# A change to a kernel

A Trainium2 kernel in Tile. Each change is traced through the code before it is run; then its result is given, and at the end why.

## The inputs

From the reference program:

~~~python
D_MODEL = 2048
BATCH = 1
SEQ = 256
DEPTH = 1
POOL_WIDTH = D_MODEL // 2
POOL_WINDOWS = (2, 4, 8, 16)
N_POOL_GROUPS = len(POOL_WINDOWS)
POOL_GROUP = POOL_WIDTH // N_POOL_GROUPS
N_Q_HEADS = 16
N_KV_HEADS = 4
GROUP = N_Q_HEADS // N_KV_HEADS
HEAD_DIM = D_MODEL // N_Q_HEADS
NSA_WIDTH = N_Q_HEADS * HEAD_DIM
KV_WIDTH = N_KV_HEADS * HEAD_DIM
CMP_BLOCK = 32
CMP_STRIDE = 16
CMP_HIDDEN = 2 * HEAD_DIM
SEL_BLOCK = 64
N_SEL = 16
WINDOW = 512
Q_BLOCK = 128
ROPE_THETA = 10000.0
EPS = 1e-6
NEG = -1e30
FORCE = 1e6
N_BRANCHES = 2
IN_SPLITS = (POOL_WIDTH, POOL_WIDTH, NSA_WIDTH, KV_WIDTH, KV_WIDTH, KV_WIDTH, KV_WIDTH,
             KV_WIDTH, KV_WIDTH, NSA_WIDTH, 3 * N_Q_HEADS)
D_IN = sum(IN_SPLITS)
kernel_name = "hybrid_pool_nsa_gated_block"
_drawn_inputs = setup_inputs
def setup_inputs(seed: int = 0) -> dict:
    key = jax.random.key(seed)
    ks = jax.random.split(key, 20)
    f32 = jnp.float32
    nrm = lambda k, shape, fan: jax.random.normal(k, shape, f32) * (fan ** -0.5)
    L = DEPTH
    return {
        "x": jax.random.normal(ks[0], (BATCH, SEQ, D_MODEL), f32),
        "norm_w": 1.0 + 0.05 * jax.random.normal(ks[1], (L, D_MODEL), f32),
        "w_in": nrm(ks[2], (L, D_MODEL, D_IN), D_MODEL),
        "pool_mix": nrm(ks[3], (L, N_POOL_GROUPS, POOL_GROUP, POOL_GROUP), POOL_GROUP),
        "pool_scale": 1.0 + 0.1 * jax.random.normal(ks[4], (L, POOL_WIDTH), f32),
        "cmp_pe_k": 0.1 * jax.random.normal(ks[5], (L, CMP_BLOCK, HEAD_DIM), f32),
        "cmp_w1_k": nrm(ks[6], (L, CMP_BLOCK, HEAD_DIM, CMP_HIDDEN), CMP_BLOCK * HEAD_DIM),
        "cmp_w2_k": nrm(ks[7], (L, CMP_HIDDEN, HEAD_DIM), CMP_HIDDEN),
        "cmp_pe_v": 0.1 * jax.random.normal(ks[8], (L, CMP_BLOCK, HEAD_DIM), f32),
        "cmp_w1_v": nrm(ks[9], (L, CMP_BLOCK, HEAD_DIM, CMP_HIDDEN), CMP_BLOCK * HEAD_DIM),
        "cmp_w2_v": nrm(ks[10], (L, CMP_HIDDEN, HEAD_DIM), CMP_HIDDEN),
        "w_pool_out": nrm(ks[11], (L, POOL_WIDTH, D_MODEL), POOL_WIDTH),
        "w_nsa_out": nrm(ks[12], (L, NSA_WIDTH, D_MODEL), NSA_WIDTH),
        "w_merge": nrm(ks[13], (L, D_MODEL, N_BRANCHES * D_MODEL), D_MODEL),
        "b_merge": 0.01 * jax.random.normal(ks[14], (L, N_BRANCHES * D_MODEL), f32),
        "w_out": nrm(ks[15], (L, D_MODEL, D_MODEL), D_MODEL),
        "final_norm_w": 1.0 + 0.05 * jax.random.normal(ks[16], (D_MODEL,), f32),
    }
def setup_inputs(seed=0):
    import zlib
    import numpy as np
    out = dict(_drawn_inputs(seed))
    spreads = {}
    factors = {'cmp_pe_k': 8.0,
     'cmp_w1_k': 3.357,
     'cmp_w2_k': 3.213,
     'cmp_pe_v': 7.552,
     'b_merge': 47.565}
    for name, (base, spread) in spreads.items():
        noise = np.random.default_rng([zlib.crc32(name.encode()), seed]).standard_normal(out[name].shape)
        drawn = base * np.exp(spread * noise) if base else spread * noise
        out[name] = __import__('jax').numpy.asarray(drawn.astype(out[name].dtype))
    for name, factor in factors.items():
        out[name] = (out[name] * factor).astype(out[name].dtype)
    return out
~~~

## The kernel

This version passes the check below.

~~~python
import math
from collections import deque
import numpy as np
import concourse.bass as bass
import concourse.bacc as bacc
import concourse.tile as tile
from concourse import mybir
from concourse.bass_utils import run_bass_kernel_spmd
F32 = mybir.dt.float32
F32R = mybir.dt.float32r
BF16 = mybir.dt.bfloat16
AF = mybir.ActivationFunctionType
OP = mybir.AluOpType
AX = mybir.AxisListType
PSUM = bass.MemoryType.PSUM
D = 2048
S = 256
KT = D // 128
PW = 1024
NQ, NKV, GRP, HD = 16, 4, 4, 128
KVW = NKV * HD
CB, CS, CH = 32, 16, 256
NCMP = (S - CB) // CS + 1
WINDOWS = (2, 4, 8, 16)
EPS = 1e-6
NEG = -1e30
SCALE = HD ** -0.5
NBR = 3 * NQ
U0 = 0
GP0 = U0 + PW
Q0 = GP0 + PW
KC0 = Q0 + D
VC0 = KC0 + KVW
KS0 = VC0 + KVW
VS0 = KS0 + KVW
KW0 = VS0 + KVW
VW0 = KW0 + KVW
GN0 = VW0 + KVW
GB0 = GN0 + D
PCOLS = list(range(U0, U0 + PW)) + list(range(GP0, GP0 + PW)) + list(range(GB0, GB0 + NBR))
PCH = [(0, 420), (420, 840), (840, 1260), (1260, 1680), (1680, 2096)]
CONST = {}
_off = 0
for _n, _w in (("ident", 128), ("m0", 272), ("m1", 272), ("cos", 128), ("sin", 256), ("inval", 1),
               ("pair", 2), ("ccos", 64), ("csin", 128), ("psc", 8), ("pek", 32), ("pev", 32),
               ("w2k", 256), ("w2v", 256)):
    CONST[_n] = (_off, _off + _w)
    _off += _w
NCONST = _off + (_off % 2)
NB = 1056
def tables():
    half = HD // 2
    inv = (10000.0 ** (-np.arange(half, dtype=np.float64) / half)).astype(np.float32)
    def rot(pos):
        ang = (pos.astype(np.float32)[:, None] * inv[None, :]).astype(np.float64)
        return np.cos(ang).astype(np.float32), np.sin(ang).astype(np.float32)
    t = {}
    t["ident"] = np.eye(128, dtype=np.float32)
    q = np.arange(128)
    causal = np.where(q[None, :] <= q[:, None], 0.0, NEG).astype(np.float32)
    n = np.arange(16)
    end = n * CS + CB - 1
    cm = [np.where((end[None, :] <= (i * 128 + q)[:, None]) & (n < NCMP)[None, :], 0.0, NEG).astype(np.float32)
          for i in range(2)]
    t["m0"] = np.concatenate([cm[0], causal, causal], 1)
    t["m1"] = np.concatenate([cm[1], np.zeros((128, 256), np.float32)], 1)
    c, s = rot(np.arange(S))
    t["cos"] = np.concatenate([c[:128], c[128:]], 1)
    t["sin"] = np.concatenate([-s[:128], s[:128], -s[128:], s[128:]], 1)
    t["inval"] = (q < CB - 1).astype(np.float32)[:, None]
    rows = np.arange(128)
    g = (rows % 32) // 16
    t["pair"] = np.stack([g == 0, g == 1], 1).astype(np.float32)
    c, s = rot(np.arange(NCMP) * CS + CB - 1)
    c, s = np.repeat(c, NKV, 0), np.repeat(s, NKV, 0)
    pad = np.zeros((128 - NCMP * NKV, half), np.float32)
    t["ccos"] = np.concatenate([c, pad], 0)
    t["csin"] = np.concatenate([np.concatenate([-s, s], 1), np.concatenate([pad, pad], 1)], 0)
    tt = np.arange(S)
    band = np.zeros((128, 4, 384), np.float32)
    icnt = np.zeros((4, S), np.float32)
    for gi, w in enumerate(WINDOWS):
        cnt = np.minimum(tt + 1, w).astype(np.float32)
        m = ((tt[:, None] <= tt[None, :]) & (tt[:, None] > tt[None, :] - w)).astype(np.float32)
        m -= np.diag(cnt)
        band[:, gi, :256] = m[:128]
        band[:, gi, 256:] = m[128:, 128:]
        icnt[gi] = 1.0 / cnt
    t["band"] = band.reshape(128, 1536)
    t["icnt"] = np.ascontiguousarray(np.broadcast_to(icnt.reshape(1, 1024), (128, 1024)))
    return t
class Unit:
    def __init__(self, n, mm=None, pre=None, post=None):
        self.n, self.mm, self.pre, self.post = n, mm, pre, post
        self.off = 0
def units_of(kind, i):
    if kind == "mix":
        return 2
    return 4 if kind == "po" else 8
def chunk(kind, i=0):
    return [(kind, i, j) for j in range(units_of(kind, i))]
def plan():
    seq = []
    for two in zip(chunk("p", 0), chunk("p", 1)):
        seq += two
    for c in (("p", 2), ("mix", 0), ("p", 3), ("p", 4), ("kc", 0), ("vc", 0)):
        seq += chunk(*c)
    for w, pair in (("w1k", ("ks", "kw")), ("w1v", ("vs", "vw"))):
        big = chunk(pair[0]) + chunk(pair[1])
        for j, u in enumerate(chunk(w)):
            seq += big[2 * j:2 * j + 2] + [u]
    for i in range(4):
        for kind in ("gn", "q", "m", "po"):
            seq += chunk(kind, i)
    for c in (("m", 4), ("m", 5), ("no", 0), ("no", 1), ("m", 6), ("no", 2), ("m", 7), ("no", 3)):
        seq += chunk(*c)
    for i in range(4):
        seq += chunk("wo", i)
    return seq
KVCOL = {"kc": KC0, "vc": VC0, "ks": KS0, "kw": KW0, "vs": VS0, "vw": VW0}
def columns(kind, i):
    if kind == "p":
        return PCOLS[PCH[i][0]:PCH[i][1]]
    if kind in KVCOL:
        return slice(KVCOL[kind], KVCOL[kind] + KVW)
    if kind == "q":
        return slice(Q0 + i * 512, Q0 + i * 512 + 512)
    if kind == "gn":
        return slice(GN0 + i * 512, GN0 + i * 512 + 512)
    return slice(i * 512, i * 512 + 512)
def width(kind, i):
    return PCH[i][1] - PCH[i][0] if kind == "p" else 512
SOURCE = {"m": "w_merge", "po": "w_pool_out", "no": "w_nsa_out", "wo": "w_out"}
def pack_weights(a):
    packed = {}
    for kind, i, j in plan():
        if j:
            continue
        if kind == "mix":
            m = a["pool_mix"].reshape(4, 2, 128, 256).transpose(2, 0, 1, 3).reshape(128, 2, 1024)
            w = m.transpose(1, 0, 2)
        elif kind in ("w1k", "w1v"):
            w = a["cmp_w1_k" if kind == "w1k" else "cmp_w1_v"].reshape(2, 8, 2, 128, CH).transpose(1, 3, 2, 0, 4)
        else:
            w = a[SOURCE.get(kind, "w_in")]
            w = w.reshape(w.shape[-2], w.shape[-1])[:, columns(kind, i)]
            w = w.reshape(w.shape[0] // 256, 2, 128, -1).transpose(0, 2, 1, 3)
        packed[kind, i] = np.ascontiguousarray(w).reshape(w.shape[0], -1)
    return np.concatenate([packed[kind, i][j] for kind, i, j in plan()])
def body(nc, tc, d, out):
    wts, xT, xn, cst, bic, nwt, bmr, fnw = (d[k] for k in ("wts", "xT", "xn", "cst", "bic", "nwt", "bmr", "fnw"))
    sb = tc.alloc_tile_pool(name="sb", bufs=1)
    cp = tc.alloc_tile_pool(name="cp", bufs=1)
    pp = tc.alloc_tile_pool(name="pp", bufs=1, space=PSUM)
    def blk(dt, name):
        return sb.tile([128, NB], dt, tag="B", bufs=NBLK, name=name)
    def half(dt, name):
        return sb.tile([128, 512], dt, tag="H", bufs=NHALF, name=name)
    def small(cols, name, bufs=4):
        return sb.tile([128, cols], F32, tag=f"s{cols}", bufs=bufs, name=name)
    def psum(tag, name):
        return pp.tile([128, 512], F32, tag=tag, bufs={"P": 4, "S": 2, "T": 2}[tag], name=name)
    mm, act, dve, pool = nc.tensor.matmul, nc.scalar.activation, nc.vector, nc.gpsimd
    def split(hi, lo, src, scale=None, eng=None):
        if scale is None:
            act(hi, src, AF.Copy)
            (eng or dve).tensor_tensor(lo, src, hi.bitcast(F32), op=OP.subtract)
        else:
            act(hi, src, AF.Copy, scale=scale)
            dve.scalar_tensor_tensor(lo, src, scale, hi.bitcast(F32), op0=OP.mult, op1=OP.subtract)
    def split4(parts, srcs):
        for (hi, lo), x in zip(parts, srcs):
            act(hi, x, AF.Copy)
        for (hi, lo), x in zip(parts, srcs):
            dve.tensor_tensor(lo, x, hi.bitcast(F32), op=OP.subtract)
    def mm3(o, ah, al, bh, bl, start, stop):
        mm(o, ah, bh, start=start, stop=False)
        mm(o, ah, bl, start=False, stop=False)
        mm(o, al, bh, start=False, stop=stop)
    nw = cp.tile([128, KT], F32, name="nw")
    ct = cp.tile([128, NCONST], F32, name="ct")
    def C(name):
        a, b = CONST[name]
        return ct[:, a:b]
    rstd = cp.tile([128, 2], F32, name="rstd")
    cosr = cp.tile([128, 2, 64], F32, name="cosr")
    sinr = cp.tile([128, 2, 2, 64], F32, name="sinr")
    gates = cp.tile([128, NQ, 2, 3], F32, name="gates")
    ss2 = cp.tile([128, 2, 5], F32, name="ss2")
    lanes = {k: deque() for k in "eacdb"}
    def later(lane, gen):
        lanes[lane].append(gen)
    def advance():
        for qd in lanes.values():
            if qd:
                try:
                    next(qd[0])
                except StopIteration:
                    qd.popleft()
    def rsqrt(r, v):
        t = small(2, "rt")[:, :v.shape[1]]
        act(r, v, AF.Sqrt)
        dve.reciprocal(r, r)
        dve.tensor_tensor(t, r, r, op=OP.mult)
        dve.tensor_tensor(t, t, v, op=OP.mult)
        dve.tensor_scalar(t, t, -0.5, 1.5, op0=OP.mult, op1=OP.add)
        return t
    xh, xl = [], []
    def x_piece(j):
        st = half(F32, f"xs{j}")
        if j == 0:
            nc.scalar.dma_start(nw, nwt)
            nc.scalar.dma_start(st[:, :256], xT[j][:, :256])
            unit_load(0, 0)
            nc.sync.dma_start(st[:, 256:], xT[j][:, 256:])
            unit_load(0, 1)
        else:
            nc.sync.dma_start(st, xT[j])
        if j % 2 == 0:
            xh.append(blk(F32R, f"xh{j}"))
            xl.append(blk(F32R, f"xl{j}"))
        return st
    def x_split(j, st, k):
        kt = 2 * j + k
        o = (kt % 4) * 256
        split(xh[kt // 4][:, o:o + 256], xl[kt // 4][:, o:o + 256], st[:, k * 256:k * 256 + 256],
              scale=nw[:, kt:kt + 1])
    def xs(kt, tok):
        o = (kt % 4) * 256 + tok * 128
        return xh[kt // 4][:, o:o + 128], xl[kt // 4][:, o:o + 128]
    sq = cp.tile([128, 512], F32, name="sq")
    ones = cp.tile([128, 2], F32, name="ones")
    def x_square(j, st):
        if j == 0:
            pool.memset(ones, 1.0)
            act(sq, st, AF.Square)
        else:
            act(st, st, AF.Square)
            pool.tensor_tensor(sq, sq, st, op=OP.add)
    def warm():
        z = half(BF16, "zero")
        dve.memset(z, 0.0)
        ps = psum("T", "warm")
        for _ in range(NWARM):
            mm(ps, z[:, :128], z, start=True, stop=True)
    def norms():
        yield
        ps = psum("T", "nrm")
        for tok in range(2):
            for k in range(2):
                o = k * 256 + tok * 128
                mm(ps[:, tok * 2:tok * 2 + 2], sq[:, o:o + 128], ones, start=k == 0, stop=k == 1)
        v = small(2, "rv")
        dve.tensor_scalar(v, ps[:, :4].rearrange("p (t c) -> p t c", t=2)[:, :, 0], 1.0 / D, EPS,
                          op0=OP.mult, op1=OP.add)
        yield
        t = rsqrt(rstd, v)
        dve.tensor_tensor(rstd, rstd, t, op=OP.mult)
        yield
    def rope_tables():
        for tok in range(2):
            r = rstd[:, tok:tok + 1]
            dve.tensor_scalar(cosr[:, tok], C("cos")[:, tok * 64:tok * 64 + 64], r, None, op0=OP.mult)
            dve.tensor_scalar(sinr[:, tok].rearrange("p a b -> p (a b)"),
                              C("sin")[:, tok * 128:tok * 128 + 128], r, None, op0=OP.mult)
        yield
    uh = [None, None]
    ul = [None, None]
    gpn = [None, None]
    mixw = []
    gpT = []
    yph, ypl = [], []
    def evac_p(i, ps):
        c0, c1 = PCH[i]
        for tok in range(2):
            r = rstd[:, tok:tok + 1]
            a, b = c0, min(c1, PW)
            if a < b:
                if uh[tok] is None:
                    uh[tok], ul[tok] = blk(F32R, f"uh{tok}"), blk(F32R, f"ul{tok}")
                split(uh[tok][:, a:b], ul[tok][:, a:b], ps[tok][:, :b - a], scale=r)
                if b < c1:
                    yield
            a, b = max(c0, PW), min(c1, 2 * PW)
            if a < b:
                if gpn[tok] is None:
                    gpn[tok] = blk(F32, f"gpn{tok}")
                act(gpn[tok][:, a - PW:b - PW], ps[tok][:, a - c0:b - c0], AF.Silu, scale=r)
            a, b = 2 * PW, c1
            if a < b:
                act(gates[:, :, tok, :], ps[tok][:, a - c0:b - c0].rearrange("p (h b) -> p h b", b=3),
                    AF.Sigmoid, scale=r)
            if tok == 0:
                yield
        if i == 2:
            later("a", pool_sums())
        if i == 4:
            later("a", pool_mix())
    plh, pll = [], []
    bt = []
    def pool_load():
        bt.extend(blk(F32, f"bt{k}") for k in range(3))
        for k, w in enumerate((1024, 512, 1024)):
            nc.sync.dma_start(bt[k][:, :w], bic[k][:, :w])
    def pool_bands():
        r1 = blk(F32R, "r1")
        r2 = blk(F32R, "r2")
        act(r1[:, :1024], bt[0][:, :1024], AF.Copy)
        act(r2[:, :512], bt[1][:, :512], AF.Copy)
        bt[:2] = [r1, r2]
        yield
    def pool_sums():
        r1, r2, ic = bt
        bt.clear()
        yield
        t = None
        for j in range(9):
            if j:
                split(plh[-1][:, o], pll[-1][:, o], t, eng=pool)
            if j == 8:
                break
            g = j // 2
            ps = psum("T", f"pp{j}")[:, :256]
            c = slice(j * 128, j * 128 + 128)
            mm(ps, uh[0][:, c], r1[:, g * 256:g * 256 + 256], start=True, stop=False)
            mm(ps, ul[0][:, c], r1[:, g * 256:g * 256 + 256], start=False, stop=False)
            mm(ps[:, 128:], uh[1][:, c], r2[:, g * 128:g * 128 + 128], start=False, stop=False)
            mm(ps[:, 128:], ul[1][:, c], r2[:, g * 128:g * 128 + 128], start=False, stop=True)
            t = half(F32, f"pt{j}")[:, :256]
            dve.tensor_tensor(t, ps, ic[:, g * 256:g * 256 + 256], op=OP.mult)
            if j % 4 == 0:
                plh.append(blk(F32R, f"plh{j}"))
                pll.append(blk(F32R, f"pll{j}"))
            o = slice((j % 4) * 256, (j % 4) * 256 + 256)
            yield
    def pool_mix():
        yield
        for j in range(8):
            ps = psum("T", f"gt{j}")
            for tok in range(2):
                nc.tensor.transpose(ps[:, tok * 128:tok * 128 + 128], gpn[tok][:, j * 128:j * 128 + 128], C("ident"))
            if j % 4 == 0:
                gpT.append(blk(F32, f"gpT{j}"))
            act(gpT[-1][:, (j % 4) * 256:(j % 4) * 256 + 256], ps[:, :256], AF.Copy, scale=C("psc")[:, j:j + 1])
            if j % 2:
                yield
        t = None
        for j in range(9):
            if j:
                split(yph[-1][:, o], ypl[-1][:, o], t, eng=pool)
            if j == 8:
                break
            g, dt = divmod(j, 2)
            ps = psum("T", f"mz{j}")[:, :256]
            for c2 in range(2):
                k = g * 2 + c2
                wh, wl = mixw[k // 4]
                o = (k % 4) * 256 + dt * 128
                ah, al = wh[:, o:o + 128], wl[:, o:o + 128]
                o = (k % 4) * 256
                mm3(ps, ah, al, plh[k // 4][:, o:o + 256], pll[k // 4][:, o:o + 256], c2 == 0, c2 == 1)
            t = half(F32, f"yt{j}")[:, :256]
            o = slice((j % 4) * 256, (j % 4) * 256 + 256)
            dve.tensor_tensor(t, ps, gpT[j // 4][:, o], op=OP.mult)
            if j % 4 == 0:
                yph.append(blk(F32R, f"yph{j}"))
                ypl.append(blk(F32R, f"ypl{j}"))
            yield
    KTt = [blk(F32R, f"KT{h}") for h in range(NKV)]
    Vt = {}
    cst_ = {}
    vstk = cp.tile([96, NKV, 128], F32R, name="vstk")
    def kth(h, a, b):
        return KTt[h][:, a:b], KTt[h][:, 528 + a:528 + b]
    def rope(ps, tok, name):
        a, b = half(F32, name + "a"), half(F32, name + "b")
        v = ps.rearrange("p (h e c) -> p h e c", h=4, e=2)
        bv = b.rearrange("p (h e c) -> p h e c", h=4, e=2)
        cb = cosr[:, tok][:, None, :].to_broadcast([128, 8, 64])
        dve.tensor_tensor(a.rearrange("p (h c) -> p h c", c=64), ps.rearrange("p (h c) -> p h c", c=64), cb, op=OP.mult)
        for e in range(2):
            sbv = sinr[:, tok, e][:, None, :].to_broadcast([128, 4, 64])
            dve.tensor_tensor(bv[:, :, e], v[:, :, 1 - e], sbv, op=OP.mult)
        pool.tensor_tensor(a, a, b, op=OP.add)
        return a
    def evac_ck(kind, ps):
        nat = []
        for tok in range(2):
            t = half(F32, f"{kind}n{tok}")
            act(t, ps[tok], AF.Copy, scale=rstd[:, tok:tok + 1])
            nat.append(t)
            if tok == 0:
                yield
        later("c", comp_in(kind, nat))
    def comp_in(kind, nat):
        A = [blk(F32, f"{kind}A{i}") for i in range(2)]
        st = [blk(F32R, f"{kind}S{i}") for i in range(4)]
        cst_[kind] = st
        pe = C("pek" if kind == "kc" else "pev")
        for tok in range(2):
            ps = psum("T", f"{kind}t{tok}")
            for h in range(4):
                nc.tensor.transpose(ps[:, h * 128:h * 128 + 128], nat[tok][:, h * 128:h * 128 + 128], C("ident"))
            yield
            pv = ps.rearrange("p (h j r) -> p h j r", h=4, r=16)
            for w in range(2):
                j0, j1 = (0, 8 - tok) if w == 0 else (1 - tok, 8)
                n0 = tok * 8 + j0 - w
                o = A[w][:, :960].rearrange("p (r n h) -> p h n r", r=16, h=4)
                for h in range(4):
                    dve.tensor_tensor(o[:, h, n0:n0 + j1 - j0, :], pv[:, h, j0:j1, :],
                                      pe[:, w * 16:w * 16 + 16][:, None, :].to_broadcast([128, j1 - j0, 16]), op=OP.add)
            yield
        for w in range(2):
            for hf in range(2):
                s = st[w * 2 + hf][:, :960].rearrange("p (r m) -> p r m", m=120)
                a = A[w][:, hf * 480:hf * 480 + 480].rearrange("p (r m) -> p r m", m=60)
                split(s[:, :, :60], s[:, :, 60:], a, eng=pool)
            yield
    def mm_w1(kind, j, ps, hl):
        wh, wl = hl
        st = cst_["kc" if kind == "w1k" else "vc"]
        for k in range(2):
            r = 2 * j + k
            for w in range(2):
                s = st[w * 2 + r // 8][:, (r % 8) * 120:(r % 8) * 120 + 120]
                o = k * 512 + w * 256
                mm(ps[:120, :256], s, wh[:, o:o + 256], start=(r == 0 and w == 0), stop=False)
                mm(ps[:120, :256], s, wl[:, o:o + 256], start=False, stop=(r == 15 and w == 1))
    def comp_out(kind, ps):
        sfx = kind[-1]
        t = half(F32, f"c{sfx}o")
        act(t[:120, :256], ps[:120, :256], AF.Copy)
        yield
        yield
        pt = psum("T", f"c{sfx}t")
        for f in range(2):
            nc.tensor.transpose(pt[:, f * 120:f * 120 + 120], t[:120, f * 128:f * 128 + 128], C("ident")[:120, :120])
        pv = pt[:, :240].rearrange("p (f a m) -> p f a m", f=2, a=2)
        t1 = half(F32, f"c{sfx}1")
        h1 = t1[:, :120].rearrange("p (f m) -> p f m", f=2)
        act(h1, pv[:, :, 0], AF.Copy)
        dve.tensor_tensor(h1, pv[:, :, 1], h1, op=OP.add)
        yield
        w2 = C("w2" + sfx)
        if sfx == "k":
            act(h1, h1, AF.Silu)
            yield
            yield
            po = psum("T", "cko")
            for f in range(2):
                mm(po[:60, :128], h1[:, f], w2[:, f * 128:f * 128 + 128], start=f == 0, stop=f == 1)
            kr = half(F32, "ckr")
            x = po[:60, :128]
            cb = C("ccos")[:60, None, :].to_broadcast([60, 2, 64])
            dve.tensor_tensor(kr[:60, :128].rearrange("p (e c) -> p e c", e=2), x.rearrange("p (e c) -> p e c", e=2), cb,
                              op=OP.mult)
            for e in range(2):
                dve.tensor_tensor(kr[:60, 128 + e * 64:192 + e * 64], x[:, 64 - e * 64:128 - e * 64],
                                  C("csin")[:60, e * 64:e * 64 + 64], op=OP.mult)
            dve.tensor_tensor(kr[:60, :128], kr[:60, :128], kr[:60, 128:256], op=OP.add)
            yield
            yield
            pt = psum("T", "ckT")
            nc.tensor.transpose(pt[:, :60], kr[:60, :128], C("ident")[:60, :60])
            pv = pt[:, :60].rearrange("p (n h) -> p h n", h=4)
            split4([kth(h, 0, 15) for h in range(4)], [pv[:, h] for h in range(4)])
            for h in range(4):
                hi, lo = kth(h, 15, 16)
                dve.memset(hi.bitcast(F32), 0.0)
                dve.memset(lo.bitcast(F32), 0.0)
            yield
        else:
            hv = half(F32, "cvh")
            hs = blk(F32, "cvs")
            hvv = hv[:, :120].rearrange("p (f n h) -> p f n h", f=2, h=4)
            act(hv[:, :120].rearrange("p (f m) -> p f m", f=2), h1, AF.Silu)
            hsv = hs[:, :768].rearrange("p (f h c n) -> p f h c n", f=2, h=4, n=16)
            dve.memset(hs[:, :768], 0.0)
            for f in range(2):
                for h in range(4):
                    dve.tensor_copy(hsv[:, f, h, :, :15], hvv[:, f, :, h][:, None, :].to_broadcast([128, 6, 15]))
            yield
            yield
            po = psum("T", "cvo")
            for h in range(4):
                for f in range(2):
                    mm(po[:96, h * 128:h * 128 + 128], hs[:, f * 384 + h * 96:f * 384 + h * 96 + 96],
                       w2[:, f * 128:f * 128 + 128], start=f == 0, stop=f == 1)
            vf = vstk.rearrange("p h e -> p (h e)")
            act(vf, po[:96], AF.Copy)
            dve.tensor_tensor(vf[32:64], po[32:64], vf[32:64].bitcast(F32), op=OP.subtract)
            yield
    def evac_k(kind, ps):
        b = 0 if kind == "ks" else 1
        rot = []
        for tok in range(2):
            rot.append(rope(ps[tok], tok, f"{kind}r{tok}"))
            if tok == 0:
                yield
        later("a", keys(kind, b, rot))
    def keys(kind, b, rot):
        yield
        for tok in range(2):
            pt = psum("T", f"{kind}T{tok}")
            for h in range(4):
                nc.tensor.transpose(pt[:, h * 128:h * 128 + 128], rot[tok][:, h * 128:h * 128 + 128], C("ident"))
            a = 16 + tok * 256 + b * 128
            split4([kth(h, a, a + 128) for h in range(4)], [pt[:, h * 128:h * 128 + 128] for h in range(4)])
            if tok == 0:
                yield
    def evac_v(kind, ps):
        b = 0 if kind == "vs" else 1
        for tok in range(2):
            t = Vt[tok, b] = blk(F32R, f"V{tok}{b}")
            split(t[:, :512], t[:, 512:1024], ps[tok], scale=rstd[:, tok:tok + 1])
            if tok == 0:
                yield
    qTt, gnT = {}, {}
    def evac_q(i, ps):
        rot = []
        for tok in range(2):
            rot.append(rope(ps[tok], tok, f"q{i}r{tok}"))
            if tok == 0:
                yield
        later("a", queries(i, rot))
    def queries(i, rot):
        yield
        qTt[i] = (blk(F32R, f"qh{i}"), blk(F32R, f"ql{i}"))
        for tok in range(2):
            pt = psum("T", f"qT{i}{tok}")
            for h in range(4):
                nc.tensor.transpose(pt[:, h * 128:h * 128 + 128], rot[tok][:, h * 128:h * 128 + 128], C("ident"))
            hi, lo = (x[:, :1024].rearrange("p (h t) -> p h t", h=4)[:, :, tok * 128:tok * 128 + 128] for x in qTt[i])
            split(hi, lo, pt.rearrange("p (h t) -> p h t", h=4))
            if tok == 0:
                yield
        for pr in range(2):
            later("b", attend(i, pr))
    def evac_gn(i, ps):
        nat = []
        for tok in range(2):
            t = half(F32, f"gn{i}{tok}")
            act(t, ps[tok], AF.Silu, scale=rstd[:, tok:tok + 1])
            nat.append(t)
        yield
        later("a", gate_t(i, nat))
    def gate_t(i, nat):
        yield
        gnT[i] = blk(F32, f"gnT{i}")
        for tok in range(2):
            pt = psum("T", f"gT{i}{tok}")
            for h in range(4):
                nc.tensor.transpose(pt[:, h * 128:h * 128 + 128], nat[tok][:, h * 128:h * 128 + 128], C("ident"))
            act(gnT[i][:, :1024].rearrange("p (h t) -> p h t", h=4)[:, :, tok * 128:tok * 128 + 128],
                pt.rearrange("p (h t) -> p h t", h=4), AF.Copy)
            yield
    yTt = {}
    def attend(hk, pr):
        nm = f"{hk}{pr}"
        Cn = small(192, f"Cn{nm}", bufs=2)
        Cv = Cn.rearrange("p (i c g n) -> p i c g n", i=2, c=3, g=2)
        P1h, P1l, P0 = blk(F32R, f"P1h{nm}"), blk(F32R, f"P1l{nm}"), blk(F32R, f"P0{nm}")
        v1h, v1l = (x[:, :1024].rearrange("p (k g q) -> p k g q", k=4, g=2) for x in (P1h, P1l))
        v0h, v0l = (P0[:, a:a + 512].rearrange("p (k g q) -> p k g q", k=2, g=2) for a in (0, 512))
        qh, ql = qTt[hk]
        Ss, cfs = {}, {}
        SC = ((0, 0, 272, 0, C("m0")), (1, 0, 272, 272, C("m1")), (1, 272, 528, 544, C("m0")[:, 16:]))
        def scores(g, js):
            hd = pr * 2 + g
            if g not in Ss:
                Ss[g] = blk(F32, f"S{nm}{g}")
            Sg = Ss[g]
            for j in js:
                tok, a, b, o, m = SC[j]
                ps = psum("S", f"S{nm}{g}{j}")[:, :b - a]
                qo = hd * 256 + tok * 128
                kh, kl = kth(hk, a, b)
                mm3(ps, qh[:, qo:qo + 128], ql[:, qo:qo + 128], kh, kl, True, True)
                dve.tensor_tensor(Sg[:, o:o + b - a], ps, m, op=OP.add)
        def probs(g):
            Sg = Ss[g]
            mx = small(6, f"mx{nm}{g}")
            sm = small(6, f"sm{nm}{g}")
            dve.tensor_reduce(mx[:, 1:3], Sg[:, 16:272].rearrange("p (b k) -> p b k", b=2), axis=AX.X, op=OP.max)
            t1 = Sg[:, 288:800].rearrange("p (k b c) -> p b k c", k=2, b=2)
            dve.tensor_reduce(mx[:, 4:6], t1, axis=AX.XY, op=OP.max)
            cc = Sg[:, :544].rearrange("p (i c) -> p i c", i=2)[:, :, :16]
            dve.tensor_reduce(mx.rearrange("p (i b) -> p i b", i=2)[:, :, 0], cc, axis=AX.X, op=OP.max)
            dve.tensor_scalar(mx, mx, -1e29, -SCALE, op0=OP.max, op1=OP.mult)
            cfs[g] = mx, sm
        def expo(g):
            Sg = Ss[g]
            mx, sm = cfs[g]
            for i in range(2):
                for b in range(3):
                    k = i * 3 + b
                    s = part(Sg, i, b)
                    act(s, s, AF.Exp, bias=mx[:, k:k + 1], scale=SCALE, accum_out=sm[:, k:k + 1])
        def part(Sg, i, b):
            if b == 0:
                return Sg[:, i * 272:i * 272 + 16]
            if i == 0:
                return Sg[:, b * 128 - 112:b * 128 + 16]
            return Sg[:, 288:800].rearrange("p (k b c) -> p b k c", k=2, b=2)[:, b - 1]
        def weigh(g):
            Sg, sm = Ss[g], cfs[g][1]
            dve.tensor_tensor(sm[:, 0:1], sm[:, 0:1], C("inval"), op=OP.add)
            dve.reciprocal(sm, sm)
            dve.tensor_tensor(sm, sm, gates[:, hk * 4 + pr * 2 + g].rearrange("p i b -> p (i b)"), op=OP.mult)
            for i in range(2):
                dve.tensor_scalar(Cv[:, i, :, g], part(Sg, i, 0)[:, None, :].to_broadcast([128, 3, 16]),
                                  sm[:, i * 3:i * 3 + 1], None, op0=OP.mult)
                for b in range(1, 3):
                    s = part(Sg, i, b)
                    dve.tensor_scalar(s, s, sm[:, i * 3 + b:i * 3 + b + 1], None, op0=OP.mult)
        def turn1(g):
            Sg = Ss[g]
            p1 = psum("T", f"p1{nm}{g}")
            for k in range(4):
                nc.tensor.transpose(p1[:, k * 128:k * 128 + 128], Sg[:, 288 + k * 128:416 + k * 128], C("ident"))
            split(v1h[:, :, g], v1l[:, :, g], p1.rearrange("p (k q) -> p k q", k=4))
        def turn0(g):
            Sg = Ss[g]
            p0 = psum("T", f"p0{nm}{g}")
            for k in range(2):
                nc.tensor.transpose(p0[:, k * 128:k * 128 + 128], Sg[:, 16 + k * 128:144 + k * 128], C("ident"))
            split(v0h[:, :, g], v0l[:, :, g], p0[:, :256].rearrange("p (k q) -> p k q", k=2))
        if pr == 0:
            yield
            yield
        scores(0, (0, 1))
        yield
        scores(0, (2,))
        probs(0)
        yield
        expo(0)
        yield
        scores(1, (0, 1))
        yield
        scores(1, (2,))
        probs(1)
        yield
        weigh(0)
        expo(1)
        yield
        yield
        turn1(0)
        yield
        turn0(0)
        weigh(1)
        yield
        yield
        turn1(1)
        yield
        turn0(1)
        yield
        pc = psum("T", f"pc{nm}")
        for i in range(2):
            nc.tensor.transpose(pc[:96, i * 128:i * 128 + 128], Cn[:, i * 96:i * 96 + 96], C("ident"))
        Pc = half(F32R, f"Pc{nm}")
        Pv = Pc[:96].rearrange("p (i g q) -> p i g q", i=2, g=2)
        pcv = pc[:96, :256].rearrange("p (i q) -> p i q", i=2)
        for g in range(2):
            act(Pv[:, :, g], pcv, AF.Copy, scale=C("pair")[:96, g:g + 1])
            dve.scalar_tensor_tensor(Pv[64:96, :, g], pcv[64:96], C("pair")[64:96, g:g + 1],
                                     Pv[64:96, :, g].bitcast(F32), op0=OP.mult, op1=OP.subtract)
        later("d", values(hk, pr, Pv, v0h, v0l, v1h, v1l))
    def values(hk, pr, Pv, v0h, v0l, v1h, v1l):
        nm = f"{hk}{pr}"
        yield
        yield
        po = psum("T", f"po{nm}")
        pov = po.rearrange("p (g t) -> p g t", g=2)
        hs = slice(hk * 128, hk * 128 + 128)
        hs2 = slice(512 + hk * 128, 640 + hk * 128)
        for i in range(2):
            o = pov[:, :, i * 128:i * 128 + 128]
            mm(o, vstk[:, hk], Pv[:, i], start=True, stop=False)
            n = 2 * (i + 1)
            vh, vl = (v0h, v0l) if i == 0 else (v1h, v1l)
            for k in range(n):
                V = Vt[k // 2, k % 2]
                mm3(o, V[:, hs], V[:, hs2], vh[:, k], vl[:, k], False, k == n - 1)
        yield
        if pr == 0:
            yTt[hk] = (blk(F32R, f"yh{hk}"), blk(F32R, f"yl{hk}"))
        t = half(F32, f"y{nm}")
        cs = slice(pr * 512, pr * 512 + 512)
        dve.tensor_tensor(t, po, gnT[hk][:, cs], op=OP.mult)
        yield
        split(yTt[hk][0][:, cs], yTt[hk][1][:, cs], t, eng=pool)
    gm = {}
    merged = {}
    mh, ml = [], []
    bbt = {}
    def load_bias(i):
        bbt[i] = half(F32, f"bb{i}")
        nc.sync.dma_start(bbt[i], bmr[:, i * 512:i * 512 + 512].to_broadcast([128, 512]))
    def evac_m(i, ps):
        bb = bbt.pop(i)
        gm[i] = blk(F32, f"gm{i}")
        for tok in range(2):
            t = gm[i][:, tok * 512:tok * 512 + 512]
            dve.scalar_tensor_tensor(t, ps[tok], rstd[:, tok:tok + 1], bb, op0=OP.mult, op1=OP.add)
            yield
        t = gm[i][:, :1024]
        act(t, t, AF.Sigmoid)
    def evac_po(i, ps):
        g = gm.pop(i)
        for tok in range(2):
            if i % 2 == 0:
                merged[tok, i // 2] = blk(F32, f"mg{tok}{i}")
            dve.tensor_tensor(merged[tok, i // 2][:, (i % 2) * 512:(i % 2) * 512 + 512], ps[tok],
                              g[:, tok * 512:tok * 512 + 512], op=OP.mult)
            if tok == 0:
                yield
    def evac_no(i, ps):
        g = gm.pop(4 + i)
        for tok in range(2):
            t = g[:, tok * 512:tok * 512 + 512]
            m = merged[tok, i // 2][:, (i % 2) * 512:(i % 2) * 512 + 512]
            dve.tensor_tensor(t, ps[tok], t, op=OP.mult)
            pool.tensor_tensor(m, m, t, op=OP.add)
            if tok == 0:
                yield
        later("a", merge_t(i))
    def merge_t(i):
        yield
        mh.append(blk(F32R, f"mh{i}"))
        ml.append(blk(F32R, f"ml{i}"))
        for tok in range(2):
            m = merged[tok, i // 2]
            pt = psum("T", f"mT{i}{tok}")
            for h in range(4):
                o = (i % 2) * 512 + h * 128
                nc.tensor.transpose(pt[:, h * 128:h * 128 + 128], m[:, o:o + 128], C("ident"))
            hi, lo = (x[i][:, :1024].rearrange("p (h t) -> p h t", h=4)[:, :, tok * 128:tok * 128 + 128] for x in (mh, ml))
            split(hi, lo, pt.rearrange("p (h t) -> p h t", h=4))
            if tok == 0:
                yield
    fn = []
    ot = {}
    xrt = {}
    vs_ = {}
    def load_res(i):
        if not fn:
            act(small(1, "warm"), rstd[:, :1], AF.Sqrt)
            for k in range(2):
                f = blk(F32, f"fn{k}")
                nc.sync.dma_start(f[:, :1024], fnw[:, k * 1024:k * 1024 + 1024].to_broadcast([128, 1024]))
                fn.append(f)
        xrt[i] = blk(F32, f"xr{i}")
        nc.sync.dma_start(xrt[i][:, :1024].rearrange("p (t c) -> p t c", t=2),
                          xn.rearrange("(t p) c -> p t c", p=128)[:, :, i * 512:i * 512 + 512])
    def residual(i, tok, ps, a, b, eng):
        if (tok, i // 2) not in ot:
            ot[tok, i // 2] = blk(F32, f"ot{tok}{i}")
        c = slice((i % 2) * 512 + a, (i % 2) * 512 + b)
        o = ot[tok, i // 2][:, c]
        xr = xrt[i][:, tok * 512 + a:tok * 512 + b]
        k = 4 if a else i
        dve.tensor_tensor(xr, ps, xr, op=OP.add)
        def rest():
            act(ps, xr, AF.Square, accum_out=ss2[:, tok, k:k + 1])
            eng.tensor_tensor(o, xr, fn[i // 2][:, c], op=OP.mult)
        return rest
    def evac_wo(i, ps):
        rest = [residual(i, tok, ps[tok], 0, 512, pool) for tok in range(2)]
        for f in rest:
            yield
            f()
    def begin(tok, n):
        v = vs_[tok] = small(1, f"fv{tok}")
        dve.tensor_reduce(v, ss2[:, tok, :n], axis=AX.X, op=OP.add)
        dve.tensor_scalar(v, v, 1.0 / D, EPS, op0=OP.mult, op1=OP.add)
    def finish(tok, n):
        v, r = vs_[tok], small(1, f"fr{tok}")
        dve.tensor_scalar(v, ss2[:, tok, n:n + 1], 1.0 / D, v, op0=OP.mult, op1=OP.add)
        act(r, v, AF.Sqrt)
        t = small(1, f"ft{tok}")
        dve.reciprocal(r, r)
        dve.scalar_tensor_tensor(t, r, v, r, op0=OP.mult, op1=OP.mult)
        dve.tensor_scalar(t, t, -0.5, 1.5, op0=OP.mult, op1=OP.add)
        for k in range(4):
            o = ot[tok, k // 2][:, k % 2 * 512:k % 2 * 512 + 512]
            dve.tensor_scalar(o, o, r, t, op0=OP.mult, op1=OP.mult)
            nc.sync.dma_start(out[tok * 128:tok * 128 + 128, k * 512:k * 512 + 512], o)
    def act_of(kind, kt, tok):
        if kind == "po":
            h, l, k = yph[kt // 4], ypl[kt // 4], kt % 4
        elif kind == "no":
            (h, l), k = yTt[kt // 4], kt % 4
        elif kind == "wo":
            h, l, k = mh[kt // 4], ml[kt // 4], kt % 4
        else:
            return xs(kt, tok)
        o = k * 256 + tok * 128
        return h[:, o:o + 128], l[:, o:o + 128]
    def chunk_units(kind, i):
        w = width(kind, i)
        nk = 8 if kind == "po" else 16
        last = kind == "wo" and i == 3
        ps = {}
        held = []
        def mm_tok(j, hl, k, tok, a=0, b=w):
            wh, wl = hl
            if (tok, a) not in ps:
                ps[tok, a] = psum("S" if (kind, i) == ("p", 1) else "P", f"{kind}{i}{tok}{a}")
            kt = 2 * j + k
            ah, al = act_of(kind, kt, tok)
            mm3(ps[tok, a][:, :b - a], ah, al, wh[:, k * w + a:k * w + b], wl[:, k * w + a:k * w + b],
                kt == 0, kt == nk - 1)
        def mk(j):
            def f(hl):
                for k in range(2):
                    for tok in range(1 if last else 2):
                        mm_tok(j, hl, k, tok)
                if last:
                    held.append((j, hl))
            return f
        evac = {"p": evac_p, "q": evac_q, "gn": evac_gn, "m": evac_m, "po": evac_po, "no": evac_no, "wo": evac_wo}
        def post():
            if last:
                begin(0, 3)
                residual(3, 0, ps[0, 0], 0, 512, dve)()
                finish(0, 3)
                for a in (0, 256):
                    for j, hl in held:
                        for k in range(2):
                            mm_tok(j, hl, k, 1, a, a + 256)
                    residual(3, 1, ps[1, a][:, :256], a, a + 256, dve)()
                    if a == 0:
                        begin(1, 4)
                finish(1, 4)
                return
            p = [ps[t, 0][:, :w] for t in range(2)]
            if kind in evac:
                later("e", evac[kind](i, p))
            else:
                later("e", (evac_ck if kind in ("kc", "vc") else evac_k if kind in ("ks", "kw") else evac_v)(kind, p))
        pre = {"m": load_bias, "wo": load_res}.get(kind)
        n = units_of(kind, i)
        return [Unit(2 * w, mk(j), pre if j == 2 else None, post if j == n - 1 else None) for j in range(n)]
    def w1_units(kind):
        box = []
        def mk(j):
            def f(hl):
                if not box:
                    box.append(psum("S", kind))
                mm_w1(kind, j, box[0], hl)
            return f
        def post():
            later("c", comp_out(kind, box[0]))
        return [Unit(1024, mk(j), None, post if j == 7 else None) for j in range(8)]
    made = {}
    units = []
    for kind, i, j in plan():
        if (kind, i) not in made:
            if kind == "mix":
                made[kind, i] = [Unit(1024, mixw.append) for _ in range(2)]
            elif kind in ("w1k", "w1v"):
                made[kind, i] = w1_units(kind)
            else:
                made[kind, i] = chunk_units(kind, i)
        units.append(made[kind, i][j])
        units[-1].i = i
    off = 0
    for u in units:
        u.off = off
        off += 128 * u.n
    N = len(units)
    raw, hl, xst, xsq = {}, {}, {}, []
    def unit_load(s, k=None):
        u = units[s]
        if s not in raw:
            raw[s] = blk(F32, f"w{s}")
        c = slice(0, u.n) if k is None else slice(k * u.n // 2, (k + 1) * u.n // 2)
        nc.sync.dma_start(raw[s][:, c], wts[u.off:u.off + 128 * u.n].rearrange("(p n) -> p n", p=128)[:, c])
    def load(s):
        if s >= N:
            return
        if s < 16 and s % 2 == 0:
            xst[s] = x_piece(s // 2)
        if s:
            unit_load(s)
        if s == 24:
            nc.sync.dma_start(ct, cst)
        if s == 18:
            pool_load()
        if units[s].pre:
            units[s].pre(units[s].i)
    def cut(s):
        if s >= N:
            return
        u = units[s]
        h, l = blk(F32R, f"h{s}"), blk(F32R, f"l{s}")
        r = raw.pop(s)
        n = u.n // 2
        st = xst.pop(s, None)
        if s == 0:
            for k in range(2):
                o = slice(k * n, k * n + n)
                dve.tensor_copy(h[:, o], r[:, o])
                x_split(0, st, k)
                dve.tensor_tensor(l[:, o], r[:, o], h[:, o].bitcast(F32), op=OP.subtract)
        else:
            if st is not None:
                for k in range(2):
                    x_split(s // 2, st, k)
            split(h[:, :u.n], l[:, :u.n], r[:, :u.n])
        if s % 2 and s < 16:
            x_square(s // 2, xsq.pop())
        if st is not None:
            xsq.append(st)
        hl[s] = (h, l)
    warm()
    loaded = cutted = 0
    for s in range(N):
        more = min(max(0, (s - (N - 28)) // 3), 5)
        while loaded <= min(s + AHEAD + more, N - 1):
            load(loaded)
            loaded += 1
        while cutted <= min(s + CUT + more, N - 1):
            cut(cutted)
            cutted += 1
        u = units[s]
        u.mm(hl.pop(s))
        if s == 14:
            later("e", norms())
        if s == 34:
            later("c", rope_tables())
        if s == 20:
            later("a", pool_bands())
        if u.post:
            u.post()
        advance()
    assert not any(lanes.values()), "work left over"
    for p in (pp, cp, sb):
        p.release()
NBLK = 46
NHALF = 8
NWARM = 8
AHEAD = 6
CUT = 3
def build():
    nc = bacc.Bacc("TRN2", target_bir_lowering=False, num_devices=1, dynamic_dma_scratch_size=1024)
    return nc
def kernel(**inputs):
    a = {k: np.asarray(v) for k, v in inputs.items()}
    t = tables()
    x = a["x"].reshape(S, D)
    arrays = {}
    arrays["wts"] = pack_weights(a)
    arrays["xT"] = np.ascontiguousarray(x.T.reshape(8, 2, 128, S).transpose(0, 2, 1, 3)).reshape(8, 128, 512)
    arrays["xn"] = np.ascontiguousarray(x)
    t["psc"] = np.ascontiguousarray(a["pool_scale"].reshape(8, 128).T)
    t["pek"] = np.ascontiguousarray(a["cmp_pe_k"].reshape(CB, HD).T)
    t["pev"] = np.ascontiguousarray(a["cmp_pe_v"].reshape(CB, HD).T)
    t["w2k"] = np.ascontiguousarray(a["cmp_w2_k"].reshape(2, 128, HD).transpose(1, 0, 2)).reshape(128, 256)
    t["w2v"] = np.ascontiguousarray(a["cmp_w2_v"].reshape(2, 128, HD).transpose(1, 0, 2)).reshape(128, 256)
    cst = np.zeros((128, NCONST), np.float32)
    for k, (lo, hi) in CONST.items():
        cst[:, lo:hi] = t[k]
    arrays["cst"] = cst
    band = t["band"].reshape(128, 4, 384)
    bic = np.zeros((3, 128, 1024), np.float32)
    bic[0] = band[:, :, :256].reshape(128, 1024)
    bic[1, :, :512] = band[:, :, 256:].reshape(128, 512)
    bic[2] = t["icnt"]
    arrays["bic"] = bic
    arrays["nwt"] = np.ascontiguousarray(a["norm_w"].reshape(KT, 128).T)
    arrays["bmr"] = np.ascontiguousarray(a["b_merge"].reshape(1, 2 * D))
    arrays["fnw"] = np.ascontiguousarray(a["final_norm_w"].reshape(1, D))
    nc = build()
    d = {k: nc.dram_tensor(k, v.shape, F32, kind="ExternalInput").ap() for k, v in arrays.items()}
    out = nc.dram_tensor("out", (S, D), F32, kind="ExternalOutput").ap()
    with tile.TileContext(nc) as tc:
        with tc.manual_schedule():
            body(nc, tc, d, out)
    r = run_bass_kernel_spmd(nc, [arrays], core_ids=[0])
    return r.results[0]["out"].reshape(1, S, D)
~~~

## The check

Each version is built for the chip and then run in the instruction-level simulator with its race detector on. The run must end, and the outputs must be finite and agree with the reference within bounds. A version can fail by a data race, a semaphore race, a deadlock, NaN or inf, wrong values, a read of memory that it has not written, or a refusal by the build. The simulator fills memory that was never written with NaN and refuses most reads of bytes that still belong to an earlier tile. Tile gives a tile its slot at its first write; tiles of one tag take their slots in the order in which the code first writes them, while other ready work may be reordered; a deadlock over slots is found when the kernel is built.

## Change 1, to the kernel above

~~~diff
--- before.py
+++ after.py
@@ -110,7 +110,7 @@
         for j, u in enumerate(chunk(w)):
             seq += big[2 * j:2 * j + 2] + [u]
     for i in range(4):
-        for kind in ("gn", "q", "m", "po"):
+        for kind in ("q", "gn", "m", "po"):
             seq += chunk(kind, i)
     for c in (("m", 4), ("m", 5), ("no", 0), ("no", 1), ("m", 6), ("no", 2), ("m", 7), ("no", 3)):
         seq += chunk(*c)
@@ -205,6 +205,19 @@
         dve.tensor_tensor(t, t, v, op=OP.mult)
         dve.tensor_scalar(t, t, -0.5, 1.5, op0=OP.mult, op1=OP.add)
         return t
+    def turn(name, srcs, dst):
+        r = blk(F32, name + "R")
+        for tok, src in enumerate(srcs):
+            dve.transpose(r[:, tok * 512:tok * 512 + 512].rearrange("p (b h j) -> p h b j", b=4, h=4),
+                          src.rearrange("p (h b j) -> p h b j", h=4, b=4))
+        yield
+        rv = r[:, :1024].rearrange("p (k b x) -> p k b x", k=2, b=4)
+        dv = dst[:, :1024].rearrange("p (k a x) -> p k a x", k=2, a=4)
+        for a in range(4):
+            for b in range(4):
+                nc.sync.dma_start(dv[32 * b:32 * b + 32, :, a], rv[32 * a:32 * a + 32, :, b])
+    def by_head(g):
+        return g[:, :1024].rearrange("p (c h j) -> p h c j", h=4, j=32)
     xh, xl = [], []
     def x_piece(j):
         st = half(F32, f"xs{j}")
@@ -335,15 +348,12 @@
             yield
     def pool_mix():
         yield
-        for j in range(8):
-            ps = psum("T", f"gt{j}")
-            for tok in range(2):
-                nc.tensor.transpose(ps[:, tok * 128:tok * 128 + 128], gpn[tok][:, j * 128:j * 128 + 128], C("ident"))
-            if j % 4 == 0:
-                gpT.append(blk(F32, f"gpT{j}"))
-            act(gpT[-1][:, (j % 4) * 256:(j % 4) * 256 + 256], ps[:, :256], AF.Copy, scale=C("psc")[:, j:j + 1])
-            if j % 2:
-                yield
+        for k in range(2):
+            gpT.append(blk(F32, f"gpT{k}"))
+            yield from turn(f"gp{k}", [gpn[tok][:, k * 512:k * 512 + 512] for tok in range(2)], gpT[k])
+            yield
+        for _ in range(TURN - 1):
+            yield
         t = None
         for j in range(9):
             if j:
@@ -361,7 +371,8 @@
                 mm3(ps, ah, al, plh[k // 4][:, o:o + 256], pll[k // 4][:, o:o + 256], c2 == 0, c2 == 1)
             t = half(F32, f"yt{j}")[:, :256]
             o = slice((j % 4) * 256, (j % 4) * 256 + 256)
-            dve.tensor_tensor(t, ps, gpT[j // 4][:, o], op=OP.mult)
+            dve.scalar_tensor_tensor(t.rearrange("p (c x) -> p c x", c=8), ps.rearrange("p (c x) -> p c x", c=8),
+                                     C("psc")[:, j:j + 1], by_head(gpT[j // 4])[:, j % 4], op0=OP.mult, op1=OP.mult)
             if j % 4 == 0:
                 yph.append(blk(F32R, f"yph{j}"))
                 ypl.append(blk(F32R, f"ypl{j}"))
@@ -501,14 +512,15 @@
         later("a", keys(kind, b, rot))
     def keys(kind, b, rot):
         yield
-        for tok in range(2):
-            pt = psum("T", f"{kind}T{tok}")
-            for h in range(4):
-                nc.tensor.transpose(pt[:, h * 128:h * 128 + 128], rot[tok][:, h * 128:h * 128 + 128], C("ident"))
-            a = 16 + tok * 256 + b * 128
-            split4([kth(h, a, a + 128) for h in range(4)], [pt[:, h * 128:h * 128 + 128] for h in range(4)])
-            if tok == 0:
-                yield
+        g = blk(F32, f"{kind}T")
+        yield from turn(kind, rot, g)
+        for _ in range(TURN):
+            yield
+        runs = [[KTt[h][:, z + 16 + b * 128:z + 400 + b * 128] for z in (0, 528)] for h in range(4)]
+        split4([[runs_of(t) for t in pair] for pair in runs],
+               [by_head(g)[:, h].rearrange("p (k a) j -> p k a j", k=2) for h in range(4)])
+    def runs_of(t):
+        return t.rearrange("p (k a j) -> p k a j", a=4, j=32)[:, ::2]
     def evac_v(kind, ps):
         b = 0 if kind == "vs" else 1
         for tok in range(2):
@@ -527,14 +539,11 @@
     def queries(i, rot):
         yield
         qTt[i] = (blk(F32R, f"qh{i}"), blk(F32R, f"ql{i}"))
-        for tok in range(2):
-            pt = psum("T", f"qT{i}{tok}")
-            for h in range(4):
-                nc.tensor.transpose(pt[:, h * 128:h * 128 + 128], rot[tok][:, h * 128:h * 128 + 128], C("ident"))
-            hi, lo = (x[:, :1024].rearrange("p (h t) -> p h t", h=4)[:, :, tok * 128:tok * 128 + 128] for x in qTt[i])
-            split(hi, lo, pt.rearrange("p (h t) -> p h t", h=4))
-            if tok == 0:
-                yield
+        g = blk(F32, f"qT{i}")
+        yield from turn(f"q{i}", rot, g)
+        for _ in range(TURN):
+            yield
+        split(*(x[:, :1024].rearrange("p (h c j) -> p h c j", h=4, j=32) for x in qTt[i]), by_head(g))
         for pr in range(2):
             later("b", attend(i, pr))
     def evac_gn(i, ps):
@@ -548,13 +557,7 @@
     def gate_t(i, nat):
         yield
         gnT[i] = blk(F32, f"gnT{i}")
-        for tok in range(2):
-            pt = psum("T", f"gT{i}{tok}")
-            for h in range(4):
-                nc.tensor.transpose(pt[:, h * 128:h * 128 + 128], nat[tok][:, h * 128:h * 128 + 128], C("ident"))
-            act(gnT[i][:, :1024].rearrange("p (h t) -> p h t", h=4)[:, :, tok * 128:tok * 128 + 128],
-                pt.rearrange("p (h t) -> p h t", h=4), AF.Copy)
-            yield
+        yield from turn(f"gn{i}", nat, gnT[i])
     yTt = {}
     def attend(hk, pr):
         nm = f"{hk}{pr}"
@@ -687,7 +690,8 @@
             yTt[hk] = (blk(F32R, f"yh{hk}"), blk(F32R, f"yl{hk}"))
         t = half(F32, f"y{nm}")
         cs = slice(pr * 512, pr * 512 + 512)
-        dve.tensor_tensor(t, po, gnT[hk][:, cs], op=OP.mult)
+        dve.tensor_tensor(t.rearrange("p (g c j) -> p g c j", g=2, j=32), po.rearrange("p (g c j) -> p g c j", g=2, j=32),
+                          by_head(gnT[hk])[:, pr * 2:pr * 2 + 2], op=OP.mult)
         yield
         split(yTt[hk][0][:, cs], yTt[hk][1][:, cs], t, eng=pool)
     gm = {}
@@ -729,16 +733,12 @@
         yield
         mh.append(blk(F32R, f"mh{i}"))
         ml.append(blk(F32R, f"ml{i}"))
-        for tok in range(2):
-            m = merged[tok, i // 2]
-            pt = psum("T", f"mT{i}{tok}")
-            for h in range(4):
-                o = (i % 2) * 512 + h * 128
-                nc.tensor.transpose(pt[:, h * 128:h * 128 + 128], m[:, o:o + 128], C("ident"))
-            hi, lo = (x[i][:, :1024].rearrange("p (h t) -> p h t", h=4)[:, :, tok * 128:tok * 128 + 128] for x in (mh, ml))
-            split(hi, lo, pt.rearrange("p (h t) -> p h t", h=4))
-            if tok == 0:
-                yield
+        g = blk(F32, f"mT{i}")
+        o = (i % 2) * 512
+        yield from turn(f"m{i}", [merged[tok, i // 2][:, o:o + 512] for tok in range(2)], g)
+        for _ in range(TURN):
+            yield
+        split(*(x[i][:, :1024].rearrange("p (h c j) -> p h c j", h=4, j=32) for x in (mh, ml)), by_head(g))
     fn = []
     ot = {}
     xrt = {}
@@ -942,6 +942,7 @@
 NHALF = 8
 NWARM = 8
 AHEAD = 6
+TURN = 4
 CUT = 3
 def build():
     nc = bacc.Bacc("TRN2", target_bir_lowering=False, num_devices=1, dynamic_dma_scratch_size=1024)
~~~

### Trace

1. Hunks in diff order.
- `plan`: each block of four becomes q, gn, m, po.
- New `turn`: takes an `r` tile (tag B), two DVE transposes and 16 sync-queue DMAs into `dst`. New `by_head`: a view.
- `pool_mix`: the PE transposes and T banks go; gpT now comes from `turn`, and `psc` moves into the later multiply.
- `keys`, `queries`, `merge_t`: `turn` into a B tile `g`, `TURN` yields, then the split into KTt, qTt or mh/ml.
- `gate_t`: `turn` straight into gnT.
- `values`: reads gnT through `by_head`.
- `TURN = 4`.

2. Is the index algebra right? The transpose reads `(h b j)` and writes `(b h j)`. The Trainium skill (VectorE page) says this transpose works on 32×32 blocks only. So r[32a+j', tok, b, h, x] = src[32a+x, h, 32b+j'].
The DMA moves rows 32a, block b to rows 32b, block a. This gives dst[32b+j', tok, a, h, x], which is feature 32b+j' and token tok·128+32a+x.
`by_head` reads `(c h j)` with c = 4·tok+a, so token = 32c+j. For a=0,b=0 the block stays; for a=1,b=2 it goes from rows 32..63 to rows 64..95; for a=3,b=3 it stays. All 16 pairs cover 128 rows × 1024 columns. The algebra holds.

3. Are the key destinations right? `z + 16 + b * 128` to `z + 400 + b * 128` is 384 columns, so k=3, and `[:, ::2]` keeps offsets 0 and 256. The old target was 16+tok·256+b·128, which is the same. For b=1, z=528 the end is 1056 = NB, in bounds. The source `by_head(g)[:, h]` is [128,8,32], split to [128,2,4,32], matching. `runs_of` is defined before any `keys` generator runs.

4. Are the operands legal? `turn`'s DMAs are SBUF to SBUF, fp32, with partitions in dim 0, and need no cast. The `pool_mix` multiply takes one PSUM input (`ps`), one SBUF tensor and a [128,1] scalar from `ct`. The `values` multiply has one PSUM input. `ct` is loaded at s=24, and the first `psc` read comes after s=42. These close.

5. Unit indices, needed for timing: p0/p1 0–15, p2 16–23, mix 24–25, p3 26–33, p4 34–41, kc 42–49, vc 50–57, w1k section 58–81, w1v section 82–105. Block i starts at b=106+28i: q b..b+7, gn to b+15, m to b+23, po to b+27. Then m4 218–225, m5 226–233, no0 234–241, no1 242–249, m6 250–257, no2 258–265, m7 266–273, no3 274–281, wo 282–313. In each step the order is `u.mm(hl.pop(s))`, then `u.post()`, then `advance()`. Lanes go in the order e, a, c, d, b.

6. Does `pool_mix` finish in time? It is queued at 42 and yields there; the turns fall at 43–46, with waits at 47–49. j=0 is at 50 and the last split at 58. The first `po` unit is at 130. It closes. The kw keys are queued at 81 and split at 87; the first scores come after 106, so these close too.

7. Are queries and gates in time? q post at b+7: `evac_q` at b+7 and b+8, `queries` yields at b+8, transposes at b+9, DMAs at b+10, split at b+14. `attend` is queued after that split, so it cannot precede it. gn post at b+15: gnT is written by the DMAs at b+18. `attend(i,0)` runs b+14 to b+28, and its `values` reads gnT at b+32. This closes.

8. Could tag B (46 slots) lock up? Take s=199. Held are x 8, KT 4, V 4, yph/ypl 4, merged 4, yT 6 and weights 9 after the matmul, making 39. Adding S 2, P1 2 and gnT 1 makes 44; `r` makes 45 and P0 46, then S0 goes.
At s=200, load and cut would raise the program-order count to 48, but mm(200) needs neither new tile and releases two. Step b+14 adds qT 2 to 44. The old order had two gnT tiles overlapping here and reached at least as much. No cycle is evident.

9. Does `merge_t` finish before its readers? `wo` has no generator dependency; it reads at fixed s: `h, l, k = mh[kt // 4], ml[kt // 4], kt % 4`. Take i=3.
- s=281: no3's last unit posts; `evac_no` does tok 0 and yields.
- s=282: tok 1, then `later("a", merge_t(i))`; lane a follows e, so `merge_t(3)` reaches its first `yield`.
- s=283: `mh.append(...)`, `ml.append(...)`, DVE transposes, yield inside `turn`.
- s=284: 16 DMAs; `turn` ends; first of four `TURN` yields.
- s=285, 286, 287: second, third and fourth.
- s=288: the split writes mh[3] and ml[3], in `advance()`.

Lane a is free of earlier work: `merge_t(2)` starts at 266 and ends at 272.

10. When is mh[3] first read? wo0 unit j is at s=282+j and uses kt=2j, 2j+1. j=0 reads mh[0]; j=5 (s=287) reads kt 10, 11, which is mh[2], written at 272. j=6 (s=288) reads kt=12, so `mh[12 // 4]` = mh[3].
At s=288 `u.mm` runs before `advance()`. The matmuls on mh[3] and ml[3] are therefore emitted before `split(*(x[i][:, :1024]...` ever writes those tiles. The list entry exists since s=283, so Python raises no IndexError.

11. Could something repair this order? `more` only widens the load and cut loops; `u.mm` stays at s. Tile's dependencies come from accesses already traced, so a read with no earlier write has no write to wait on; the later split becomes a write after that read. The old `merge_t` split tok 0 at 283 and tok 1 at 284, ahead of 288. The four added waits and the DMA step move the write to 288, one step too late. For i=0..2 the writes are at 248, 256 and 272, all before 282.

12. Weighing: layout, operands and slots hold as traced. The fault is certain on every schedule because it is in program order: wo0 unit 6 reads mh[3]/ml[3] as matmul operands before anything has written them. The expected first sign is a read of never-written memory. The builder refusing a tile with no slot is a smaller possibility, and NaN would follow only if the read were let through.

Verdict before the run: it reads memory that it has not written, or goes out of bounds (chance of passing: 4 in 100).

### Result

The version read memory that it had not written, or went out of bounds.

~~~text
RuntimeError: Attempt to read data for sbuf tensor mh3_7283 (id: 1169) accessed memory that's potentially conflicting with
  - h281_7171 (line 156, 
~~~

## Trying a fix

Steps 9 and 10 found this fault. The message's `mh3_7283` (id 1169) is mh[3], read at unit 288 before the split in `merge_t(3)` writes it; `h281_7171` (line 156), a cut half of a weight unit, is named as the conflict. The list is cut there.

~~~diff
--- before.py
+++ after.py
@@ -737,5 +737,5 @@
         o = (i % 2) * 512
         yield from turn(f"m{i}", [merged[tok, i // 2][:, o:o + 512] for tok in range(2)], g)
-        for _ in range(TURN):
+        for _ in range(TURN - 1):
             yield
         split(*(x[i][:, :1024].rearrange("p (h c j) -> p h c j", h=4, j=32) for x in (mh, ml)), by_head(g))
~~~

With three waits, at 284 to 286, the split of `merge_t(3)` is traced in the advance of 287, before unit 288 reads mh[3] and ml[3]. Each merge takes its mh and ml slots one step sooner; about 36 of 46 B slots are live at 247 and about 28 at 287. The remaining risk is a fault elsewhere in `turn`, such as its transposes or 16 DMAs, that the first message hid. Chance of passing: 85 in 100.

The patched version passed the check.

The pass confirms that the split now precedes unit 288, and `turn` with its key and query layouts passes in the simulator; the patched version was not run on a chip. This cures the fault and gives up one of four wait steps per merge. The margin is one step: `TURN = 5` would bring the fault back. "about 28 at 287" is too high: `merged` is last read at 283, so at most 25 slots are live.

## Why change 1 failed

The deciding rule comes from the emission order in the code: a read gets a dependency only on writes already traced, and `u.mm(hl.pop(s))` stands before `advance()` in each step. Before the change the per-token splits ran at 283 and 284, which kept these lines in order.

A chip would compute wrong values (not run): nothing puts the split before the matmuls, so they would multiply leftover bytes.

The trace in hindsight. The forecast was right, and steps 9 to 11 decided it. Recounting the unit indices and the generator yields gives the same numbers. One label is loose: step 4's "s=24" is the unit number passed to `load`, which with `AHEAD = 6` is called in step 18; its conclusion stands. Step 8's "No cycle is evident" and "reached at least as much" were judgements, not a full count; the patched version builds and passes, which settles the deadlock doubt for it. It keeps `turn`, `by_head` and the key runs, so its pass settles the layout and operand doubts of steps 2 to 4 for the simulator only. The runs showed no second fault.

To carry over. When a change lengthens a generator that fills a tile, recount, for each reader, the step of the last write to the bytes it reads against that reader's fixed unit index, and note whether the reader is emitted before `advance()` in that same step.
